# A change to a kernel

A Trainium2 kernel in Tile. Each change is traced through the code before it is run; then its result is given, and at the end why.

## The inputs

From the reference program:

~~~python
D_MODEL = 1024
BATCH = 1
SEQ = 1024
DEPTH = 1
RWKV_HEAD = 64
D_RWKV = D_MODEL // 2
N_RWKV_HEADS = D_RWKV // RWKV_HEAD
DECAY_LORA = 64
AAA_LORA = 64
GATE_LORA = 160
LN_X_EPS = 64e-5
D_CONV = D_MODEL // 2
CONV_WIDTH = 3
N_MEM = 256
N_XHEADS = 4
XHEAD_DIM = D_MODEL // N_XHEADS
D_FF = 4 * D_MODEL
RMS_EPS = 1e-6
SPLITS = (D_RWKV, D_RWKV, D_RWKV, DECAY_LORA, AAA_LORA, GATE_LORA,
          D_CONV, D_CONV, D_CONV,
          D_MODEL, D_MODEL)
D_IN = sum(SPLITS)
RWKV_COLS = 3 * D_RWKV + DECAY_LORA + AAA_LORA + GATE_LORA
kernel_name = "hybrid_rwkv7_shortconv_xattn_block"
_drawn_inputs = setup_inputs
def setup_inputs(seed: int = 0) -> dict:
    key = jax.random.key(seed)
    ks = jax.random.split(key, 32)
    it = iter(range(32))
    f32 = jnp.float32
    L = DEPTH
    def nrm(shape, scale):
        return scale * jax.random.normal(ks[next(it)], shape, f32)
    def gain(shape):
        return 1.0 + 0.05 * jax.random.normal(ks[next(it)], shape, f32)
    return {
        "x": nrm((BATCH, SEQ, D_MODEL), 1.0),
        "mem": nrm((BATCH, N_MEM, D_MODEL), 1.0),
        "norm_mix": gain((L, D_MODEL)),
        "w_in": nrm((L, D_MODEL, D_IN), D_MODEL ** -0.5),
        "b_gate": nrm((L, 2 * D_MODEL), 0.01),
        "mu_shift": jax.random.uniform(ks[next(it)], (L, RWKV_COLS), f32),
        "w0": jax.random.uniform(ks[next(it)], (L, D_RWKV), f32, -6.0, -1.0),
        "w_lora_w": nrm((L, DECAY_LORA, D_RWKV), 0.1 * DECAY_LORA ** -0.5),
        "a0": nrm((L, D_RWKV), 0.1),
        "w_lora_a": nrm((L, AAA_LORA, D_RWKV), AAA_LORA ** -0.5),
        "w_lora_g": nrm((L, GATE_LORA, D_RWKV), GATE_LORA ** -0.5),
        "k_k": 0.85 + nrm((L, D_RWKV), 0.05),
        "k_a": gain((L, D_RWKV)),
        "r_k": nrm((L, N_RWKV_HEADS, RWKV_HEAD), 0.1),
        "ln_x_w": gain((L, D_RWKV)),
        "ln_x_b": nrm((L, D_RWKV), 0.01),
        "conv_w": nrm((L, CONV_WIDTH, 1, D_CONV), CONV_WIDTH ** -0.5),
        "w_proj_a": nrm((L, D_RWKV, D_MODEL), D_RWKV ** -0.5),
        "w_proj_b": nrm((L, D_CONV, D_MODEL), D_CONV ** -0.5),
        "w_out_mix": nrm((L, D_MODEL, D_MODEL), D_MODEL ** -0.5),
        "norm_xattn": gain((L, D_MODEL)),
        "norm_mem": gain((L, D_MODEL)),
        "w_q": nrm((L, D_MODEL, D_MODEL), D_MODEL ** -0.5),
        "w_kv": nrm((L, D_MODEL, 2 * D_MODEL), D_MODEL ** -0.5),
        "w_xo": nrm((L, D_MODEL, D_MODEL), D_MODEL ** -0.5),
        "norm_mlp": gain((L, D_MODEL)),
        "w_up": nrm((L, D_MODEL, D_FF), D_MODEL ** -0.5),
        "w_down": nrm((L, D_FF, D_MODEL), D_FF ** -0.5),
        "norm_final": gain((D_MODEL,)),
    }
def setup_inputs(seed=0):
    import zlib
    import numpy as np
    out = dict(_drawn_inputs(seed))
    spreads = {}
    factors = {'b_gate': 8.0,
     'w_lora_w': 8.0,
     'a0': 6.042,
     'k_k': 4.264,
     'k_a': 4.005,
     'ln_x_w': 4.198,
     'ln_x_b': 8.0,
     'norm_xattn': 8.0,
     'norm_mem': 7.587,
     'norm_mlp': 6.105}
    for name, (base, spread) in spreads.items():
        noise = np.random.default_rng([zlib.crc32(name.encode()), seed]).standard_normal(out[name].shape)
        drawn = base * np.exp(spread * noise) if base else spread * noise
        out[name] = __import__('jax').numpy.asarray(drawn.astype(out[name].dtype))
    for name, factor in factors.items():
        out[name] = (out[name] * factor).astype(out[name].dtype)
    return out
~~~

## The kernel

This version passes the check below. Parts that the changes do not touch are left out, as marked.

~~~python
import math
from contextlib import ExitStack
import concourse.bass as bass
import concourse.tile as tile
from concourse import mybir
from concourse.masks import make_identity
from concourse._compat import with_exitstack
F32 = mybir.dt.float32
F32R = mybir.dt.float32r
AF = mybir.ActivationFunctionType
ALU = mybir.AluOpType
AX = mybir.AxisListType
PSUM = bass.MemoryType.PSUM
DRAM = bass.MemoryType.DRAM
P = 128
D = 1024
S = 1024
NB = 2
TB = 512
KD = D // P
C = 64
NCH = TB // C
HC = 512
NMEM = 256
DFF = 4096
RMS_EPS = 1e-6
LN_EPS = 64e-5
KAPPA = math.exp(-0.5)
OFF_R, OFF_K, OFF_V = 0, 512, 1024
OFF_WA, OFF_GD, OFF_CB, OFF_CC, OFF_CX, OFF_GA = 1536, 1664, 1824, 2336, 2848, 3360
VEC_ROWS = [
# ... lines 32 to 34 left out
GAPS = []
class Scheduler:
    def __init__(self, nc):
        self.nc = nc
        self.free = {"PE": 0.0, "DVE": 0.0, "ACT": 0.0, "POOL": 0.0, "SP": 0.0, "DMA": 0.0, "LD": 0.0}
        self.writes, self.reads, self.base, self.end = {}, {}, {}, {}
        self.side = []
        self.opn, self.lastidx, self.allocs, self.log = 0, {}, [], []
        global LAST
        LAST = self
    def check(self, bufs):
        import traceback
        by = {}
        for tag, key, idx, where in self.allocs:
            liv = by.setdefault(tag, [])
            liv[:] = [(k, w) for k, w in liv if self.lastidx.get(k, 0) > idx]
            if len(liv) >= bufs[tag]:
                print("SLOT CLASH", tag, "at op", idx, where, "live:", [(k, w, self.lastidx[k]) for k, w in liv])
            liv.append((key, where))
    @staticmethod
    def size(ap):
        n = 1
        for d in ap.shape[1:]:
            n *= d
        return n
    @staticmethod
    def key(ap):
        return getattr(ap, "tensor", ap).name
# ... lines 63 to 93 left out
        st = None
        for _ in range(passes):
# ... lines 96 to 101 left out
    def proxies(self):
        return (Proxy(self, "PE", self.nc.tensor), Proxy(self, "ACT", self.nc.scalar),
                Proxy(self, "DVE", self.nc.vector), Proxy(self, "POOL", self.nc.gpsimd),
                Proxy(self, "SP", self.nc.sync))
    @staticmethod
    def region(ap):
        if not hasattr(ap, "ap"):
            return 0, 1 << 40, 0, 1 << 40
        dims = ap.ap
        step = dims[0][0]
        if step == 0 or getattr(ap, "space", None) == DRAM:
            return 0, 1 << 40, 0, 1 << 40
        p0, lo = ap.offset // step, ap.offset % step
        hi = lo + 1 + sum((n - 1) * st for st, n in dims[1:])
        return p0, p0 + dims[0][1], lo, hi
    @staticmethod
    def over(a, b):
        return a[0] < b[1] and b[0] < a[1] and a[2] < b[3] and b[2] < a[3]
    def written(self, ap, eng=None):
        k, r = self.key(ap), self.region(ap)
        t = self.base.get(k, 0.0)
        for q, end, lat, e in self.writes.get(k, ()):
            if self.over(q, r) and not e == eng == "PE":
                t = max(t, end if e == eng != "POOL" else end + lat)
        return t
    def read(self, ap):
        k, r = self.key(ap), self.region(ap)
        return max([0.0] + [end for q, end in self.reads.get(k, ()) if self.over(q, r)])
# ... lines 130 to 169 left out
    def now(self):
        return self.free["PE"]
    def need(self, *tiles):
        return max(self.written(t) for t in tiles)
    def pace(self, eng, slack=0.3):
        return self.free[eng] - slack
    def spawn(self, gen, first=False):
        c = [gen, 0.0]
        if first:
            self.side.insert(0, c)
        else:
            self.side.append(c)
        return c
    def is_ready(self, c):
        return c[1]() if callable(c[1]) else c[1] <= self.now()
    def step(self, c):
        try:
            w = next(c[0])
            c[1] = self.now() if w is None else w
            return True
        except StopIteration:
            return False
    def run(self, main):
        m = [main, 0.0]
        live = True
        while live or self.side:
# ... lines 196 to 200 left out
            else:
# ... lines 202 to 206 left out
                g = m[0]
                while getattr(g, "gi_yieldfrom", None) is not None: g = g.gi_yieldfrom
                GAPS.append((max(0, min(w) - self.free["PE"]), self.free["PE"], g.gi_frame.f_code.co_name + ":" + str(g.gi_frame.f_lineno) if g.gi_frame else "end", "cond" if callable(m[1]) else "time"))
                self.free["PE"] = max(self.free["PE"], min(w))
class Proxy:
    def __init__(self, sch, name, eng):
        self.sch, self.name, self.eng = sch, name, eng
    def __getattr__(self, meth):
        fn = getattr(self.eng, meth)
        def call(*args, **kw):
            aps = [a for a in list(args) + [v for k, v in kw.items() if k != "accum_out"] if hasattr(a, "shape")]
            outs = [aps[0]] + ([kw["accum_out"]] if kw.get("accum_out") is not None else [])
            self.sch.note(self.name, "pow" if kw.get("op") == ALU.pow else meth, outs, aps[1:])
            return fn(*args, **kw)
        return call
@with_exitstack
def tile_hybrid_block(
    ctx: ExitStack, tc: tile.TileContext,
    x, mem, norm_mix, w_in, b_gate, mu_shift, w0, w_lora_w, a0, w_lora_a, w_lora_g,
    k_k, k_a, r_k, ln_x_w, ln_x_b, conv_w, w_proj_a, w_proj_b, w_out_mix, norm_xattn,
    norm_mem, w_q, w_kv, w_xo, norm_mlp, w_up, w_down, norm_final, out,
):
    nc = tc.nc
    sch = Scheduler(nc)
    PE, ACT, DVE, POOL, SP = sch.proxies()
    ctx.enter_context(tc.manual_schedule())
    cp = ctx.enter_context(tc.tile_pool(name="cp", bufs=1))
    sp = ctx.enter_context(tc.tile_pool(name="sp", bufs=1))
    pp = ctx.enter_context(tc.tile_pool(name="pp", bufs=1, space=PSUM))
    dp = ctx.enter_context(tc.tile_pool(name="dp", bufs=1, space=DRAM))
    uid = [0]
    def nm(s):
        uid[0] += 1
        return f"{s}_{uid[0]}"
    BUFS = {"H": 16, "P": 24, "wr": 2, "wh": 2, "wl": 2, "st": 4, "sh": 2, "ex": 2, "sm": 8, "s1": 4, "s2": 4, "uv": 2,
            "g": 3, "s": 2, "c": 2, "y": 1}
    slots = {}
    def slot(tag, t):
        q = slots.setdefault(tag, [])
        if len(q) == BUFS[tag]:
            old = min(q, key=lambda u: sch.end.get(u, 0.0))
            q.remove(old)
            sch.base[sch.key(t)] = sch.end.get(old, 0.0)
        q.append(sch.key(t))
        import sys as _s
        f = _s._getframe(2)
        sch.allocs.append((tag, sch.key(t), sch.opn, f"{f.f_code.co_name}:{f.f_lineno}"))
        return t
    def sb(tag, shape, dt=F32):
        return slot(tag, sp.tile(shape, dt, tag=tag, name=nm(tag), bufs=BUFS[tag]))
    def ps(tag, shape):
        return slot(tag, pp.tile(shape, F32, tag=tag, name=nm("ps" + tag), bufs=BUFS[tag]))
    held = {"n": 4}
    def hold(shape, dt=F32):
        held["n"] += 1
        return sb("P", shape, dt)
    def drop(n):
        held["n"] -= n
    def const(shape, name, dt=F32):
        return cp.tile(shape, dt, tag=name, name=name)
    def scratch(shape, name):
        return dp.tile(shape, F32, tag=name, name=name)
    def mm(o, l, r, start=True, stop=True):
        PE.matmul(o, l, r, start=start, stop=stop)
    def blk(b):
        return slice(b * TB, (b + 1) * TB)
    need, pace = sch.need, sch.pace
    pend = {"st": 0}
    def dma(dst, src, key=None):
        names = [sch.key(dst)] + (["st"] if sch.key(src).startswith("st") else [])
        def gen():
            yield need(src, dst)
            SP.dma_start(dst, src)
            for n in names:
                pend[n] -= 1
            if key is not None:
                done.add(key)
        for n in names:
            pend[n] = pend.get(n, 0) + 1
        sch.spawn(gen(), first=True)
    def settled(*ds):
        return lambda: all(pend.get(sch.key(d), 0) == 0 for d in ds)
    evs = {"n": 0}
    def room():
        return pend["st"] < 2 and evs["n"] < 2
    grow = sb("st", [KD, P])
    ACT.dma_start(grow[:], norm_mix[0].rearrange("(r c) -> r c", c=P))
    xt = {}
    for i in range(4):
        xt[i] = sb("P", [P, D])
        SP.dma_start(xt[i][:], x[0, i * P:(i + 1) * P, :])
    vrow = sb("st", [P, P])
    POOL.memset(vrow, 0.0)
    vsrc = {
        "w0": w0, "a0": a0, "kk": k_k, "ka": k_a, "rk": r_k, "lnw": ln_x_w, "lnb": ln_x_b,
        "conv": conv_w, "bg": b_gate, "nmix": norm_mix, "nx": norm_xattn, "nmem": norm_mem,
        "nmlp": norm_mlp, "nfin": norm_final, "mu": mu_shift,
    }
    vcol, row = {}, 0
    for i, (name, n) in enumerate(VEC_ROWS):
        vcol[name] = row
        src = vsrc[name]
        q = ACT
        if name == "mu":
            q.dma_start(vrow[0:14, :], src[0, 0:1792].rearrange("(r c) -> r c", c=P))
            q.dma_start(vrow[14:15, 0:32], src[0:1, 1792:1824])
        elif name == "rk":
            q.dma_start(vrow[row:row + n, :], src[0].rearrange("(r h) c -> r (h c)", h=2))
        elif name == "conv":
            q.dma_start(vrow[row:row + n, :], src[0].rearrange("w o (r c) -> (w o r) c", c=P))
        elif name == "nfin":
            q.dma_start(vrow[row:row + n, :], src.rearrange("(r c) -> r c", c=P))
        else:
            q.dma_start(vrow[row:row + n, :], src[0].rearrange("(r c) -> r c", c=P))
        row += n
    wlist = []
    def w_cols(w, c0, k0=0):
        return [(w[k0:k0 + D, c0:c0 + P].rearrange("(k p) n -> p k n", p=P), 0, KD)], [P, KD, P]
    def w_pair(wa, wb, c0):
        return [(w[:, c0:c0 + P].rearrange("(k p) n -> p k n", p=P), 4 * i, 4 * i + 4) for i, w in enumerate((wa, wb))], \
            [P, KD, P]
    def w_wide(w, k0, c0):
        return [(w[k0:k0 + 512, c0:c0 + 256].rearrange("(k p) n -> p k n", p=P), 0, 4)], [P, 4, 256]
    ws = {"raw": 0, "split": 0, "closed": 0, "next": 0, "raws": {}, "tiles": {}}
    def w_raw(i):
        raw = ws["raws"][i] = sb("wr", wlist[i][1])
        return raw
    def w_load(i, raw):
        for src, k0, k1 in wlist[i][0]:
            SP.dma_start(raw[:, k0:k1, :], src)
        ws["raw"] += 1
    def w_loads():
        for i in range(2, len(wlist)):
            yield lambda: i < ws["split"] + 2
            raw = w_raw(i)
            yield need(raw) - 0.3
            w_load(i, raw)
    def w_splits():
        for i in range(len(wlist)):
            yield lambda: i < ws["closed"] + 2 and i < ws["raw"]
            raw = ws["raws"].pop(i)
            yield need(raw) - 0.2
            hi = sb("wh", wlist[i][1], F32R)
            lo = sb("wl", wlist[i][1], F32R)
            ACT.activation(hi[:], raw[:], AF.Copy)
            yield need(hi) - 0.3
            (POOL if i < 2 else DVE).tensor_tensor(lo[:], raw[:], hi[:].bitcast(F32), op=ALU.subtract)
            ws["tiles"][i] = (hi, lo)
            ws["split"] += 1
    def w_take(out_):
        i = ws["next"]
        ws["next"] += 1
        yield lambda: i in ws["tiles"]
        out_.append(ws["tiles"].pop(i))
    def w_close():
        ws["closed"] += 1
    win = w_in[0]
    def job_off(kind, i):
        return {"r": OFF_R, "k": OFF_K, "v": OFF_V, "wa": OFF_WA, "gd": OFF_GD, "cb": OFF_CB,
                "cc": OFF_CC, "cx": OFF_CX, "ga": OFF_GA, "gb": OFF_GA + D}[kind] + i * P
    PROJ = [("wa", 0), ("k", 0), ("r", 0), ("v", 0), ("k", 1), ("r", 1), ("v", 1), ("k", 2), ("gd", 0), ("gd", 1),
# ... lines 368 to 376 left out
        wlist += [w_cols(w[0], n * P) for n in range(KD)]
    for q in range(4):
        wlist += [w_cols(w_up[0], q * D + n * P) for n in range(KD)]
        wlist += [w_cols(w_down[0], n * P, q * D) for n in range(KD)]
    for i in range(2):
        w_load(i, w_raw(i))
    for i in range(4, 8):
        xt[i] = sb("P", [P, D])
        SP.dma_start(xt[i][:], x[0, i * P:(i + 1) * P, :])
    ident = const([P, P], "ident")
    make_identity(nc, ident)
    gps = ps("y", [P, KD])
    PE.transpose(gps[:], grow[:], ident[0:KD, 0:KD])
    gmix = const([P, KD], "gmix")
    DVE.tensor_copy(gmix[:], gps[:])
    vec = const([P, P], "vec")
    def vc(name, i=0):
        c = vcol[name] + i
        return vec[:, c:c + 1]
    def vspan(name):
        n = dict(VEC_ROWS)[name]
        return vec[:, vcol[name]:vcol[name] + n]
    cv = {}
    ones1 = const([P, 1], "ones1")
    POOL.memset(ones1, 1.0)
    mhalf = const([P, 8], "mhalf")
    POOL.memset(mhalf, -0.5)
    def derived(name, src, mul, add=None):
        t = const([P, dict(VEC_ROWS)[src]], name)
        if add is None:
            POOL.tensor_scalar(t[:], vspan(src), mul, None, op0=ALU.mult)
        else:
            POOL.tensor_scalar(t[:], vspan(src), mul, add, op0=ALU.mult, op1=ALU.add)
        return t
    def constants():
        yield need(vrow)
        vps = ps("y", [P, P])
        PE.transpose(vps[:], vrow[:], ident[:])
        yield need(vps)
        DVE.tensor_copy(vec[:], vps[:])
        cv["omu"] = derived("omu", "mu", -1.0, 1.0)
        cv["hw0"] = derived("hw0", "w0", 0.5)
        cv["ha0"] = derived("ha0", "a0", 0.5)
        cv["hkk"] = derived("hkk", "kk", 0.5)
        cv["nkk"] = derived("nkk", "kk", -1.0)
        cv["hka"] = derived("hka", "ka", 0.5)
        cv["oka"] = derived("oka", "ka", -0.5, 1.0)
        cv["hbg"] = derived("hbg", "bg", 0.5)
        bd1 = const([P, 2], "bd1")
        POOL.memset(bd1, 0.0)
        POOL.memset(bd1[0:64, 0:1], 1.0)
        POOL.memset(bd1[64:128, 1:2], 1.0)
        bdo = const([P, P], "bdo")
        POOL.memset(bdo, 0.0)
        POOL.memset(bdo[0:64, 0:64], 1.0)
        POOL.memset(bdo[64:128, 64:128], 1.0)
        cmat = const([P, 2, 64], "cmat")
        POOL.memset(cmat, 0.0)
        POOL.tensor_scalar(cmat[0:64, 0, :], ident[0:64, 0:64], -1.0 / 64, None, op0=ALU.add)
        POOL.tensor_scalar(cmat[64:128, 1, :], ident[64:128, 64:128], -1.0 / 64, None, op0=ALU.add)
        msk = const([P, P], "msk")
        POOL.memset(msk, 1.0)
        POOL.affine_select(msk[0:64, 0:64], msk[0:64, 0:64], pattern=[[1, 64]], compare_op=ALU.is_gt,
                           fill=0.0, base=0, channel_multiplier=-1)
        POOL.affine_select(msk[0:64, 64:128], msk[0:64, 64:128], pattern=[[1, 64]], compare_op=ALU.is_ge,
                           fill=0.0, base=0, channel_multiplier=-1)
        POOL.tensor_copy(msk[64:128, :], msk[0:64, :])
        rst = const([P, 4, C], "rst")
        POOL.memset(rst, 1.0)
        POOL.memset(rst[:, :, 0:1], 0.0)
        cv.update(bd1=bd1, bdo=bdo, cmat=cmat, msk=msk, rst=rst)
        done.add("cv")
# ... lines 449 to 459 left out
    done = set()
    def until(*keys):
        return lambda: all(k in done for k in keys)
    def split(hi, lo, src, hi_eng=None, lo_eng=None):
        if hi_eng is DVE:
            DVE.tensor_copy(hi, src)
        else:
            ACT.activation(hi, src, AF.Copy)
        (lo_eng or DVE).tensor_tensor(lo, src, hi.bitcast(F32), op=ALU.subtract)
    def mm3(o, wh, wl, xh, xl, start, stop):
        mm(o, wh, xh, start, False)
        mm(o, wh, xl, False, False)
        mm(o, wl, xh, False, stop)
    def mm3y(o, wh, wl, xh, xl, start, stop):
        mm(o, wh, xh, start, False)
        yield
        mm(o, wh, xl, False, False)
        yield
        mm(o, wl, xh, False, stop)
        yield
    def two(t):
        return [t[:, blk(b)] for b in range(NB)]
    def gemm(jobs, xh, xl, evac, key=None, scale=None):
        for i in range(0, len(jobs), 2):
            pair = []
            for t in jobs[i:i + 2]:
                w = []
                yield from w_take(w)
                pair.append((t, w[0]))
            for b in range(NB):
                if i == 0:
                    os_ = [ps(t, [P, TB]) for t in (("g", "y") if key == "h" and b else ("g", "g"))]
                    for k in range(KD):
                        if key is not None:
                            yield until((key, b, k))
                        for (t, (wh, wl)), o in zip(pair, os_):
                            yield need(wl, xl[k][b])
                            yield from mm3y(o[:], wh[:, k, :], wl[:, k, :], xh[k][b], xl[k][b], k == 0, k == KD - 1)
                    if b == NB - 1:
                        for _ in pair:
                            w_close()
                    for (t, _), o in zip(pair, os_):
                        if scale is not None:
                            yield until((scale, b))
                        yield room
                        evac(t, b, o)
                    continue
                for t, (wh, wl) in pair:
                    o = ps("g", [P, TB])
                    yield need(wl, o)
                    for k in range(KD):
                        yield from mm3y(o[:], wh[:, k, :], wl[:, k, :], xh[k][b], xl[k][b], k == 0, k == KD - 1)
                    if b == NB - 1:
                        w_close()
                    if scale is not None:
                        yield until((scale, b))
                    yield room
                    evac(t, b, o)
    def rstd_of(ss, n, scale, eps):
        m = sb("sm", [P, 8])
        DVE.tensor_scalar(m[:, :n], ss, scale, eps, op0=ALU.mult, op1=ALU.add)
        r = sb("sm", [P, 8])
        POOL.tensor_tensor(r[:, :n], m[:, :n], mhalf[:, :n], op=ALU.pow)
        return r
    def over_partitions(r, dst):
        yield need(r)
        o = ps("s", [P, TB])
        for i in range(4):
            mm(o[:, i * P:(i + 1) * P], r[:, i:i + 1].to_broadcast([P, P]), ident[:])
        yield need(o)
        ACT.activation(dst, o[:], AF.Copy)
    def gained(hi, lo, x_, g):
        ACT.activation(hi, x_, AF.Copy, scale=g)
        DVE.scalar_tensor_tensor(lo, x_, g, hi.bitcast(F32), op0=ALU.mult, op1=ALU.subtract)
    def ss_add(acc, b, n, X, tag="ex"):
        if n == 0:
            acc[b] = sb(tag, [P, TB])
            ACT.activation(acc[b][:], X, AF.Square)
        else:
            q = sb("st", [P, TB])
            ACT.activation(q[:], X, AF.Square)
            DVE.tensor_tensor(acc[b][:], acc[b][:], q[:], op=ALU.add)
    def mean_square(acc):
        o = ps("s", [P, 4])
        for i in range(4):
            mm(o[:, i:i + 1], acc[:, i * P:(i + 1) * P], ones1[:])
        return o
    hh_ = [sb("H", [P, S], F32R) for _ in range(KD)]
    hl_ = [sb("H", [P, S], F32R) for _ in range(KD)]
    hh, hl = [two(t) for t in hh_], [two(t) for t in hl_]
    X = [sb("P", [P, S]) for _ in range(KD)]
    Rt = sb("P", [P, NB, TB])
    def x_stage(b, tags):
        if b:
            yield until(("r1", 0))
        xs = [xt[4 * b + i] for i in range(4)]
        for k0 in range(0, KD, len(tags)):
            o = [ps(t, [P, TB]) for t in tags]
            for i in range(4):
                yield need(xs[i])
                for k in range(len(tags)):
                    PE.transpose(o[k][:, i * P:(i + 1) * P], xs[i][:, (k0 + k) * P:(k0 + k + 1) * P], ident[:])
                yield
            for k in range(len(tags)):
                yield max(pace("DVE", 1.0), need(o[k]))
                n, xk = k0 + k, X[k0 + k][:, blk(b)]
                ACT.activation(hh[n][b], o[k][:], AF.Copy, scale=gmix[:, n:n + 1])
                if k % 2:
                    ACT.activation(xk, o[k][:], AF.Copy)
                DVE.scalar_tensor_tensor(hl[n][b], o[k][:], gmix[:, n:n + 1], hh[n][b].bitcast(F32),
                                         op0=ALU.mult, op1=ALU.subtract)
                if k % 2 == 0:
                    DVE.tensor_copy(xk, o[k][:])
                done.add(("h", b, n))
        done.add(("x", b))
        ss = sb("sm", [P, 8])
        for i in range(4):
            ACT.activation(xs[i][:], xs[i][:], AF.Square, accum_out=ss[:, i:i + 1])
        r = rstd_of(ss[:, :4], 4, 1.0 / D, RMS_EPS)
        yield from over_partitions(r, Rt[:, b])
        done.add(("r1", b))
        for k in range(KD):
            dma(d_x[k * P:(k + 1) * P, blk(b)], X[k][:, blk(b)], ("xd", b, k))
    prevs, lora = {}, {}
    def load_lora():
        raw = sb("st", [P, HC])
        SP.dma_start(raw[0:64, :], w_lora_w[0])
        SP.dma_start(raw[64:128, :], w_lora_a[0])
        t = sb("P", [P, 2, HC], F32R)
        yield need(raw)
# ... lines 590 to 592 left out
        done.add(("lw", "wa"))
        for i, (n, r0) in enumerate(((128, 0), (32, 128))):
            raw = sb("st", [P, HC])
            SP.dma_start(raw[0:n, :], w_lora_g[0, r0:r0 + n, :])
            t = sb("P", [P, 2, HC], F32R)
            yield need(raw)
# ... lines 599 to 601 left out
    def shift_evac(o, b, mi, t):
        s = sb("sh", [P, TB + 1])
        DVE.tensor_tensor(s[:, 1:TB + 1], o[:], Rt[:, b], op=ALU.mult)
        if b == 0:
            POOL.memset(s[:, 0:1], 0.0)
        else:
            POOL.tensor_copy(s[:, 0:1], prevs[t][:, 0:1])
        yield need(s)
        yield until("cv")
        a = sb("st", [P, TB])
        ACT.activation(a[:], s[:, 1:TB + 1], AF.Copy, scale=cv["omu"][:, mi:mi + 1])
        if b == 0:
            last = sb("s1", [P, 2])
            POOL.tensor_copy(last[:, 0:1], s[:, TB:TB + 1])
            prevs[t] = last
        yield max(need(a), pace("DVE"))
        DVE.scalar_tensor_tensor(a[:], s[:, 0:TB], vc("mu", mi), a[:], op0=ALU.mult, op1=ALU.add)
        return a
    def lora_side(name, parts, b, dst, fin):
        yield until(("x", 1))
        for j in range(4):
            o2 = ps("c", [P, TB])
            cs = slice(j * P, (j + 1) * P)
            for m, ((lh, ll, p0, p1), xh_, xl_) in enumerate(parts):
                yield need(xl_, ll)
                mm3(o2[:], lh[p0:p1, cs], ll[p0:p1, cs], xh_[p0:p1, :], xl_[p0:p1, :], m == 0, m == len(parts) - 1)
            yield need(o2)
            yield room
            z = sb("st", [P, TB])
            fin(z, o2, j)
            dma(dst[cs, blk(b)], z[:], (name, j, b))
    def wa_side(wh, wl, b):
        def fin_w(z, o2, j):
            ACT.activation(z[:], o2[:], AF.Tanh, scale=0.5, bias=cv["hw0"][:, j:j + 1])
            DVE.tensor_scalar(z[:], z[:], 0.5, 0.5, op0=ALU.mult, op1=ALU.add)
        def fin_a(z, o2, j):
            ACT.activation(z[:], o2[:], AF.Tanh, scale=0.5, bias=cv["ha0"][:, j:j + 1])
        yield until(("lw", "wa"))
        yield from lora_side("w", [(lora["w", 0], wh, wl)], b, d_sw, fin_w)
        yield from lora_side("a", [(lora["a", 0], wh, wl)], b, d_ta, fin_a)
        drop(1)
    def gd_side(tiles, b):
        def fin(z, o2, j):
            ACT.activation(z[:], o2[:], AF.Copy)
        yield until(("lw", "g"))
        yield from lora_side("g", [(lora["g", m], tiles[m][:, 0], tiles[m][:, 1]) for m in range(2)], b, d_g, fin)
        drop(2)
    def proj_evac(t, b, o):
        g = proj_stream(t, b, o)
        evs["n"] += 1
        c = sch.spawn(g, first=True)
        if not sch.step(c):
            sch.side.remove(c)
    def proj_stream(t, b, o):
        kind, i = t
        if kind in "rkv":
            mi = "rkv".index(kind) * 4 + i
            q = yield from shift_evac(o, b, mi, t)
            dma(d_rkv["rkv".index(kind)][i * P:(i + 1) * P, blk(b)], q[:], (kind, i, b))
        elif kind == "wa":
            q = yield from shift_evac(o, b, 12, t)
            yield need(q)
# ... lines 664 to 681 left out
        elif kind in ("ga", "gb"):
            gi = (0 if kind == "ga" else 8) + i
            z = sb("st", [P, TB])
# ... lines 685 to 689 left out
            z = sb("st", [P, TB])
# ... lines 691 to 707 left out
            y = sb("st", [P, TB])
# ... lines 709 to 711 left out
                DVE.scalar_tensor_tensor(y[:], u[:, m:m + TB], vc("conv", 4 * m + i), y[:], op0=ALU.mult, op1=ALU.add)
# ... lines 713 to 716 left out
            z = sb("st", [P, TB])
# ... lines 718 to 720 left out
    HALF = (slice(0, 64), slice(64, 128))
    state = {}
    open_s = {"n": 0}
    def take_s():
        yield lambda: open_s["n"] < BUFS["s"]
        open_s["n"] += 1
    def give_s():
        open_s["n"] -= 1
    def c3(ap):
        return ap.rearrange("p (c t) -> p c t", c=NCH)
    def rows(ap, n):
        return ap.rearrange("p (o n) -> p o n", o=1).to_broadcast([64, n, ap.shape[-1]])
    def wkv_prepare(w):
# ... lines 734 to 736 left out
        rk_ = sb("P", [P, 2, TB])
        r, k = rk_[:, 0, :], rk_[:, 1, :]
        vs_ = sb("P", [P, 2, TB])
        v, sw = vs_[:, 0, :], vs_[:, 1, :]
        ta_ = sb("P", [P, 2, TB])
# ... lines 742 to 747 left out
        tm_ = sb("P", [P, 2, TB])
# ... lines 749 to 759 left out
        ACT.activation(em, cum, AF.Exp, scale=KAPPA)
        yield need(ex)
        pc = sb("sm", [P, 8])
        DVE.tensor_copy(pc[:], ex[:, :, C])
        w["pc"] = pc
        ACT.activation(sq, k, AF.Square, scale=vc("kk", j))
        T1 = [sb("P", [P, NCH, 2 * C]) for _ in range(2)]
        w["T1"] = T1
        BK = sb("P", [P, NCH, 2 * C])
# ... lines 769 to 773 left out
        for h in range(2):
            H = HALF[h]
# ... lines 776 to 790 left out
        d2 = sb("sm", [P, 8])
# ... lines 792 to 797 left out
        nx_ = sb("P", [P, 2, TB])
        qb_ = sb("P", [P, 2, TB])
        NT, XT = c3(nx_[:, 0, :]), c3(nx_[:, 1, :])
        QZ, bv = c3(qb_[:, 0, :]), qb_[:, 1, :]
        w["nx"], w["NT"], w["QZ"], w["XT"], w["bv"] = nx_, NT, QZ, XT, bv
        def evac_products(o, q, h):
            H, O = HALF[h], HALF[1 - h]
            c4 = slice(4 * q, 4 * q + 4)
            yield max(pace("DVE"), need(o))
            DVE.tensor_tensor(NT[H, c4, :], o[H, :, 0:C],
                              d2[H, c4].rearrange("p (c o) -> p c o", o=1).to_broadcast([64, 4, C]), op=ALU.mult)
            yield pace("DVE")
            DVE.tensor_tensor(T1[h][O, c4, :], o[O], rows(msk[O], 4), op=ALU.mult)
            yield pace("DVE")
            DVE.tensor_tensor(QZ[H, c4, :], o[H, :, C:2 * C], rows(msk[H, C:2 * C], 4), op=ALU.mult)
            give_s()
# ... lines 814 to 835 left out
        SV = sb("P", [P, NCH, 2, C])
# ... lines 837 to 842 left out
        for h in range(2):
            O = HALF[1 - h]
# ... lines 845 to 848 left out
        POOL.tensor_tensor(ta, ta, k, op=ALU.mult)
        yield max(pace("DVE"), need(ta_))
        DVE.scalar_tensor_tensor(sq, r, vc("rk", j), ta, op0=ALU.mult, op1=ALU.mult)
# ... lines 852 to 858 left out
    def wkv_relayout(w):
        dn = dp.tile([4, NCH, 32, 32], F32, tag="dn", name=nm("dn"), bufs=2)
        for h in range(2):
            for d in range(2):
                r0 = h * 64 + d * 32
                SP.dma_start(dn[d * 2 + h].rearrange("c s t -> s c t"), w["NT"][r0:r0 + 32, :, d * 32:d * 32 + 32])
        Lb = sb("P", [P, 32, 32])
        for g in range(4):
            SP.dma_start(Lb[32 * g:32 * g + 32], dn[:].rearrange("e c s t -> (e c) s t"))
        w["Lb"] = Lb
    def wkv_invert(w):
# ... lines 870 to 873 left out
        XN, HT = xn_[:, :, 0:32], xn_[:, :, 32:64]
# ... lines 875 to 888 left out
        dz = dp.tile([32, 8, 4, 32], F32, tag="dz", name=nm("dz"), bufs=2)
# ... lines 890 to 918 left out
    def wkv_chain(w):
# ... lines 920 to 927 left out
        Y = ps("y", [P, TB])
        def fill(c):
            UV = sb("uv", [P, 2, C])
            for h in range(2):
                POOL.tensor_copy(UV[HALF[1 - h], h, :], SV[HALF[1 - h], c, h, :])
            return UV
        nxt = fill(0)
        for c in range(NCH):
            UV = nxt
# ... lines 937 to 943 left out
            if not last or b == 0:
                s0 = sb("s2", [P, C])
                for h in range(2):
                    H = HALF[h]
# ... lines 948 to 957 left out
            if not last or b == 0:
# ... lines 959 to 961 left out
                for h in range(2):
                    H = HALF[h]
                    mm(os_[H, :], BKt[:, c, h, :], UV[:, h, :])
                for h in range(2):
                    H = HALF[h]
                    DVE.scalar_tensor_tensor(state[j][H, :] if last else SV[H, c + 1, h, :], os_[H], pc[H, c:c + 1],
                                             s0[H, :], op0=ALU.mult, op1=ALU.add)
            for h in range(2):
                H = HALF[h]
# ... lines 971 to 993 left out
        DVE.scalar_tensor_tensor(ys, ys, vc("lnw", j), o[:], op0=ALU.mult, op1=ALU.mult)
        yield pace("DVE")
        DVE.scalar_tensor_tensor(ys, ys, vc("lnb", j), w["bv"], op0=ALU.add, op1=ALU.add)
# ... lines 997 to 999 left out
    ORDER = [(0, 0), (1, 0), (0, 1), (1, 1), (2, 0), (3, 0), (2, 1), (3, 1)]
    windows = {}
    def wkv_prepares():
        yield until(*[("xd", b, k) for b in range(NB) for k in range(KD)])
        for i, (j, b) in enumerate(ORDER):
            w = windows[i] = {"j": j, "b": b}
            yield until(*[(n, j, b) for n in "krvwa"])
            yield lambda: held["n"] + 10 <= BUFS["P"]
            held["n"] += 10
            print('PREP',i,round(sch.now()))
            yield from wkv_prepare(w)
            print('PREPEND',i,round(sch.now()))
            drop(3)
            done.add(("prep", i))
    def wkv_inverts():
        for i in range(len(ORDER)):
            yield until(("prep", i))
            print('INV',i,round(sch.now()))
            yield from wkv_invert(windows[i])
            print('INVEND',i,round(sch.now()))
            drop(1)
            done.add(("win", i))
    def wkv_chains():
        yield until(*[(n, j, 1) for j in range(4) for n in "wag"])
        drop(3)
        for i in range(len(ORDER)):
            yield until(("win", i))
            print('CHAIN',i,round(sch.now()))
            yield from wkv_chain(windows[i])
            print('CHAINEND',i,round(sch.now()))
            done.add(("chain", i))
# ... lines 1031 to 1037 left out
        mt = [sb("P", [P, D]) for _ in range(2)]
        junk = sb("P", [P, D])
        ss = sb("sm", [P, 8])
# ... lines 1041 to 1073 left out
            z = sb("st", [P, NMEM])
# ... lines 1075 to 1089 left out
                z = sb("st", [P, 256])
# ... lines 1091 to 1104 left out
                hi, lo = sb("P", [P, S], F32R), sb("P", [P, S], F32R)
# ... lines 1106 to 1118 left out
    def gate_loads():
        yield until("proj")
        for n in range(KD):
            for name, goff in (("b", 8), ("a", 0)):
                yield lambda: thn["n"] < 4
                yield until(("tg", goff + n, 0), ("tg", goff + n, 1))
                thn["n"] += 1
                t = sb("P", [P, S])
                SP.dma_start(t[:], d_tg[(goff + n) * P:(goff + n + 1) * P, :])
                th[name, n] = t
    def merge(mgh, mgl):
        for n in range(KD):
# ... lines 1131 to 1152 left out
            thn["n"] -= 2
    def norm_side(acc, b, dst, key, power):
        yield need(acc[b])
        o = mean_square(acc[b])
# ... lines 1157 to 1160 left out
            m, r = sb("sm", [P, 8]), sb("sm", [P, 8])
# ... lines 1162 to 1164 left out
        dst[b] = sb("ex", [P, TB])
        yield from over_partitions(r, dst[b][:])
        done.add((key, b))
    def resid_gemm(xh_, xl_, d_old, gname, d_new, key, res, rtag, first=None, power=-0.5):
        Xn = []
        acc, res["r"] = {}, {}
        def loads():
            yield settled(d_old)
            for n in range(KD):
                if first is not None:
                    yield until(*first(n))
                t = sb("P", [P, S])
                SP.dma_start(t[:], d_old[n * P:(n + 1) * P, :])
                Xn.append(t)
        sch.spawn(loads())
        def evac(n, b, o):
            if n == 0 and b == 0:
                h_ = [sb(rtag, [P, S], F32R) for _ in range(KD)]
                l_ = [sb(rtag, [P, S], F32R) for _ in range(KD)]
                res["h"], res["l"] = [two(t) for t in h_], [two(t) for t in l_]
            xn = Xn[n][:, blk(b)]
            DVE.tensor_tensor(xn, o[:], xn, op=ALU.add)
            gained(res["h"][n][b], res["l"][n][b], xn, vc(gname, n))
            done.add((key, b, n))
            ss_add(acc, b, n, xn)
            if d_new is not None:
                dma(d_new[n * P:(n + 1) * P, blk(b)], xn)
            if n == KD - 1:
                sch.spawn(norm_side(acc, b, res["r"], key + "r", power))
        yield from gemm(list(range(KD)), xh_, xl_, evac, key="o" if first is not None else None)
        res["X"] = Xn
    qs, kvs, os_h, os_l = {}, {}, {}, {}
    att = {"tiles": 0, "probs": 0, "H": 0}
    def att_load(hd):
        kv = []
        for src in (d_kt[hd * 256:(hd + 1) * 256, :], d_vm[:, hd * 256:(hd + 1) * 256]):
            raw = sb("st", [P, 2, 256])
            SP.dma_start(raw[:], src.rearrange("(a p) n -> p a n", p=P))
            t = sb("P", [P, 2, 2, 256], F32R)
            yield need(raw)
            split(t[:, 0], t[:, 1], raw[:])
            kv.append(t)
        kvs[hd] = kv
# ... lines 1208 to 1215 left out
        mx = sb("sm", [P, 8])
# ... lines 1217 to 1226 left out
        att["tiles"] -= 1
        done.add(("pt", hd, b, i))
    def att_out(hd, b, pr):
        vt = kvs[hd][1]
        th_, tl_ = sb("H", [P, 2, TB], F32R), sb("H", [P, 2, TB], F32R)
        for d in range(2):
# ... lines 1233 to 1235 left out
            for m in range(2):
                yield from mm3y(o[:], vt[:, 0, m, d * P:(d + 1) * P], vt[:, 1, m, d * P:(d + 1) * P],
                                pr[m][:, 0], pr[m][:, 1], m == 0, m == 1)
            if d == 1:
# ... lines 1240 to 1245 left out
    def att_queue():
        yield settled(d_kt, d_vm)
        yield from att_load(0)
        for hd in range(4):
            for b in range(NB):
                yield until(("q", hd, b))
                yield lambda: hd in kvs
                pt = [ps("c", [P, TB]) for _ in range(2)]
                for i in range(4):
                    yield lambda: att["tiles"] < 2
                    att["tiles"] += 1
                    sch.spawn(att_tile(hd, b, i, pt), first=True)
                yield until(*[("pt", hd, b, i) for i in range(4)])
                yield lambda: att["probs"] < 2
                att["probs"] += 1
# ... lines 1261 to 1263 left out
                    t = sb("P", [P, 2, TB], F32R)
# ... lines 1265 to 1267 left out
                sch.spawn(att_out(hd, b, pr), first=True)
                if b == 0 and hd < 3:
                    if hd > 0:
                        yield until(("o", 1, 2 * hd - 1))
                    sch.spawn(att_load(hd + 1))
    def attention(h2):
        for hd in range(4):
            if hd > 1:
                yield until(("pt", hd - 2, 1, 3))
            for b in range(NB):
                qs[hd, b] = (sb("H", [P, 2, TB], F32R), sb("H", [P, 2, TB], F32R))
            def q_evac(i, b, o):
                qh, ql = qs[hd, b]
                t = sb("st", [P, TB])
                DVE.tensor_tensor(t[:], o[:], h2["r"][b][:], op=ALU.mult)
                split(qh[:, i], ql[:, i], t[:])
                if i == 1:
                    done.add(("q", hd, b))
            yield from gemm([0, 1], h2["h"], h2["l"], q_evac, key="h2" if hd == 0 else None, scale="h2r")
    def final(acc, b, X3):
        r = []
        for i in range(4):
            t0 = b * TB + i * P
            y = sb("P", [P, D])
# ... lines 1292 to 1301 left out
            for h in range(2):
                yield need(o[h], r)
                of = o[h][:].rearrange("p a b -> p (a b)")
                yf = y[:, h * 512:(h + 1) * 512]
                if h:
                    ACT.activation(yf, of, AF.Copy, scale=r[:, i:i + 1])
                else:
                    DVE.tensor_scalar(yf, of, r[:, i:i + 1], None, op0=ALU.mult)
                dma(out[0, t0:t0 + P, h * 512:(h + 1) * 512], yf)
    def main():
        sch.spawn(w_splits())
        sch.spawn(x_stage(0, "gggsscc" + "y"))
        yield until(("h", 0, KD - 1))
        sch.spawn(x_stage(1, "sscc"))
        sch.spawn(constants())
        sch.spawn(w_loads())
        sch.spawn(load_lora())
        sch.spawn(wkv_chains())
        sch.spawn(wkv_inverts())
        sch.spawn(wkv_prepares())
        sch.spawn(mem_prep())
        sch.spawn(merge_loads())
        sch.spawn(gate_loads())
        yield from gemm(PROJ, hh, hl, proj_evac, key="h", scale="r1")
        done.add("proj")
        print('PROJEND',round(sch.now()))
        yield from mem_kv()
        print('MEMEND',round(sch.now()))
        mgh = [two(sb("H", [P, S], F32R)) for _ in range(KD)]
        mgl = [two(sb("H", [P, S], F32R)) for _ in range(KD)]
        yield from merge(mgh, mgl)
        h2 = {}
        yield from resid_gemm(mgh, mgl, d_x, "nx", d_x2, "h2", h2, "P")
        sch.spawn(att_queue())
        yield from attention(h2)
        h3 = {}
        def first(n):
            return [("o", 0, 7)] if n < 2 else [("o", 1, 7)]
        yield from resid_gemm(os_h, os_l, d_x2, "nmlp", None, "h3", h3, "P", first, -1.0)
        X3, acc = h3["X"], {}
        for q in range(4):
            uh_ = [sb("H", [P, S], F32R) for _ in range(KD)]
            ul_ = [sb("H", [P, S], F32R) for _ in range(KD)]
            uh, ul = [two(t) for t in uh_], [two(t) for t in ul_]
            def up_evac(n, b, o):
                t = sb("st", [P, TB])
                ACT.activation(t[:], o[:], AF.Relu)
                POOL.tensor_tensor(t[:], t[:], t[:], op=ALU.mult)
                split(uh[n][b], ul[n][b], t[:])
                done.add(("u", q, b, n))
            yield from gemm(list(range(KD)), h3["h"], h3["l"], up_evac, key="h3" if q == 0 else None)
            def down_evac(n, b, o):
                xn = X3[n][:, blk(b)]
                t = sb("st", [P, TB])
                DVE.tensor_tensor(t[:], o[:], h3["r"][b][:], op=ALU.mult)
                DVE.tensor_tensor(xn, t[:], xn, op=ALU.add)
                if q == 3:
                    ss_add(acc, b, n, xn, "sh")
                    ACT.activation(xn, xn, AF.Copy, scale=vc("nfin", n))
                    if n == KD - 1:
                        sch.spawn(final(acc, b, X3))
            yield from gemm(list(range(KD)), uh, ul, down_evac, scale="h3r")
    sch.run(main())
    sch.check(BUFS)
    import collections
    for lo in range(0, 2400, 200):
        d = collections.Counter(); n = collections.Counter()
        for g, t, wh, k in GAPS:
            if lo <= t < lo + 200:
                d[wh, k] += g; n[wh, k] += 1
        print("GAPS", lo, [(k, round(v, 1), n[k]) for k, v in d.most_common(9) if v > .4])
    print("PLANNED", sch.free)
_INS = ["x", "mem", "norm_mix", "w_in", "b_gate", "mu_shift", "w0", "w_lora_w", "a0", "w_lora_a", "w_lora_g",
        "k_k", "k_a", "r_k", "ln_x_w", "ln_x_b", "conv_w", "w_proj_a", "w_proj_b", "w_out_mix", "norm_xattn",
        "norm_mem", "w_q", "w_kv", "w_xo", "norm_mlp", "w_up", "w_down", "norm_final"]
_OUTS = [((1, S, D), "float32")]
def kernel(**inputs):
# ... lines 1379 to 1385 left out
    for name in _INS:
        a = _np.ascontiguousarray(inputs[name])
        arrays[f"in_{name}_dram"] = a
        args.append(nc.dram_tensor(f"in_{name}_dram", a.shape, _mybir.dt.from_np(a.dtype), kind="ExternalInput").ap())
    for i, (shape, dtype) in enumerate(_OUTS):
        dt = _mybir.dt.from_np(_np.dtype(dtype))
        args.append(nc.dram_tensor(f"out_{i}_dram", shape, dt, kind="ExternalOutput").ap())
    with _tile.TileContext(nc) as tc:
        tile_hybrid_block(tc, *args)
    r = _run(nc, [arrays], core_ids=[0])
    got = tuple(r.results[0][f"out_{i}_dram"] for i in range(len(_OUTS)))
    return got[0]
~~~

## The check

Each version is built for the chip and then run in the instruction-level simulator with its race detector on. The run must end, and the outputs must be finite and agree with the reference within bounds. A version can fail by a data race, a semaphore race, a deadlock, NaN or inf, wrong values, a read of memory that it has not written, or a refusal by the build. The simulator fills memory that was never written with NaN and refuses most reads of bytes that still belong to an earlier tile. Tile gives a tile its slot at its first write; tiles of one tag take their slots in the order in which the code first writes them, while other ready work may be reordered; a deadlock over slots is found when the kernel is built.

## Change 1, to the kernel above

~~~diff
--- before.py
+++ after.py
@@ -480,50 +480,52 @@
     def two(t):
         return [t[:, blk(b)] for b in range(NB)]
     def gemm(jobs, xh, xl, evac, key=None, scale=None):
-        for i in range(0, len(jobs), 2):
+        def finish(t, b, o):
+            if scale is not None:
+                yield until((scale, b))
+            yield room
+            evac(t, b, o)
+        start = 0
+        if key is not None:
+            start = 2
             pair = []
-            for t in jobs[i:i + 2]:
+            for t in jobs[:2]:
                 w = []
                 yield from w_take(w)
                 pair.append((t, w[0]))
             for b in range(NB):
-                if i == 0:
-                    os_ = [ps(t, [P, TB]) for t in (("g", "y") if key == "h" and b else ("g", "g"))]
-                    for k in range(KD):
-                        if key is not None:
-                            yield until((key, b, k))
-                        for (t, (wh, wl)), o in zip(pair, os_):
-                            yield need(wl, xl[k][b])
-                            yield from mm3y(o[:], wh[:, k, :], wl[:, k, :], xh[k][b], xl[k][b], k == 0, k == KD - 1)
-                    if b == NB - 1:
-                        for _ in pair:
-                            w_close()
-                    for (t, _), o in zip(pair, os_):
-                        if scale is not None:
-                            yield until((scale, b))
-                        yield room
-                        evac(t, b, o)
-                    continue
-                for t, (wh, wl) in pair:
-                    o = ps("g", [P, TB])
-                    yield need(wl, o)
-                    for k in range(KD):
+                os_ = [ps(t, [P, TB]) for t in (("g", "y") if key == "h" and b else ("g", "g"))]
+                for k in range(KD):
+                    yield until((key, b, k))
+                    for (t, (wh, wl)), o in zip(pair, os_):
+                        yield need(wl, xl[k][b])
                         yield from mm3y(o[:], wh[:, k, :], wl[:, k, :], xh[k][b], xl[k][b], k == 0, k == KD - 1)
-                    if b == NB - 1:
+                if b == NB - 1:
+                    for _ in pair:
                         w_close()
-                    if scale is not None:
-                        yield until((scale, b))
-                    yield room
-                    evac(t, b, o)
+                for (t, _), o in zip(pair, os_):
+                    yield from finish(t, b, o)
+        for t in jobs[start:]:
+            w = []
+            yield from w_take(w)
+            wh, wl = w[0]
+            for b in range(NB):
+                o = ps("g", [P, TB])
+                yield need(wl, o)
+                for k in range(KD):
+                    yield from mm3y(o[:], wh[:, k, :], wl[:, k, :], xh[k][b], xl[k][b], k == 0, k == KD - 1)
+                if b == NB - 1:
+                    w_close()
+                yield from finish(t, b, o)
     def rstd_of(ss, n, scale, eps):
         m = sb("sm", [P, 8])
         DVE.tensor_scalar(m[:, :n], ss, scale, eps, op0=ALU.mult, op1=ALU.add)
         r = sb("sm", [P, 8])
         POOL.tensor_tensor(r[:, :n], m[:, :n], mhalf[:, :n], op=ALU.pow)
         return r
-    def over_partitions(r, dst):
+    def over_partitions(r, dst, tag="s"):
         yield need(r)
-        o = ps("s", [P, TB])
+        o = ps(tag, [P, TB])
         for i in range(4):
             mm(o[:, i * P:(i + 1) * P], r[:, i:i + 1].to_broadcast([P, P]), ident[:])
         yield need(o)
@@ -551,7 +553,7 @@
     Rt = sb("P", [P, NB, TB])
     def x_stage(b, tags):
         if b:
-            yield until(("r1", 0))
+            yield until(("h", 0, KD - 1))
         xs = [xt[4 * b + i] for i in range(4)]
         for k0 in range(0, KD, len(tags)):
             o = [ps(t, [P, TB]) for t in tags]
@@ -576,7 +578,7 @@
         for i in range(4):
             ACT.activation(xs[i][:], xs[i][:], AF.Square, accum_out=ss[:, i:i + 1])
         r = rstd_of(ss[:, :4], 4, 1.0 / D, RMS_EPS)
-        yield from over_partitions(r, Rt[:, b])
+        yield from over_partitions(r, Rt[:, b], "s" if b else "g")
         done.add(("r1", b))
         for k in range(KD):
             dma(d_x[k * P:(k + 1) * P, blk(b)], X[k][:, blk(b)], ("xd", b, k))
@@ -1311,7 +1313,6 @@
     def main():
         sch.spawn(w_splits())
         sch.spawn(x_stage(0, "gggsscc" + "y"))
-        yield until(("h", 0, KD - 1))
         sch.spawn(x_stage(1, "sscc"))
         sch.spawn(constants())
         sch.spawn(w_loads())
~~~

### Trace

1. The diff, hunk by hunk.
 - `gemm`: the paired first trip now runs only if `key` is not None. All other jobs run singly with one `w_take` each. It touches "wh"/"wl" (2 slots each), "g" (3 banks) and "y" (1 bank).
 - `over_partitions` gains `tag`; its [128, 512] F32 tile is one 2 KiB bank.
 - `x_stage`: stage 1 waits for `("h", 0, 7)` instead of `("r1", 0)`.
 - `x_stage`: the stage 0 broadcast moves from "s" to "g".
 - `main`: `yield until(("h", 0, KD - 1))` goes. Everything spawned below it, and the first `gemm`, may now start at once.

2. `gemm` without a key. For `down_evac`, eight jobs run, start = 0. Each trip takes one (hi, lo) pair, makes two "g" tiles in turn and calls `w_close()` once after b = 1. Closes per job: 1, total 8, as before. Split 2 waits for `i < ws["closed"] + 2`, that is closed = 1, which job 0 delivers. No stall. `start` is also the name of a parameter of `mm3y`, but in a different function; inside `gemm` the start flag is passed as `k == 0`. With q > 0 the up GEMM has no key, and its `xl` tiles are complete from before.

3. `gemm` with a key. PROJ job 0 and job 1 form the pair, then `jobs[2:]` follow. `attention` passes `[0, 1]`: for hd = 0 the pair runs and `jobs[2:]` is empty. For hd = 1..3 key is None and two single jobs run. Each evacuates i = 0, b = 0, then i = 0, b = 1, then i = 1. `done.add(("q", hd, b))` happens at i == 1, after `qh[:, 0]` was written. Both `qs[hd, b]` exist before the GEMM. For `resid_gemm` after `merge`, key is None: `evac` makes its tiles at n == 0, b == 0, which still comes first. Closed by `if n == 0 and b == 0:`.

4. The "g" bank for the broadcast. Stage 0 holds g0, g1, g2; then the GEMM's two tiles; then the broadcast tile. At most the two accumulators and the broadcast are live: 3 banks. The accumulators are evacuated only after `until((scale, b))`, with scale "r1", which needs the broadcast. Does the broadcast need an accumulator released first? It has the third bank, once g2 is read, and g2 is read before `("h", 0, 2)`. The next "g" tile, for b = 1, is written after both evacuations have been called. No cycle here.

5. The GEMM's first writes against g1 and g2 of stage 0. `yield until((key, b, k))` with k = 0 allows a write once g0 is read. The second accumulator wants g1. All transposes of stage 0 are already issued by then (the evacuation loop follows the `for i in range(4)` loop), so the reads of g1 depend on no later PE work. The PE can stand and ACT and DVE go on. Moreover both weight splits must be issued first, and their loads follow `xt[0..3]` on the queue. This is tight in program order but not a cycle on the engines.

6. Stage 1 and the "s"/"c" banks. Its tiles are made after `until(("h", 0, KD - 1))`, when all eight stage 0 banks have had their last read issued. `xt[4..7]` are loaded before `main`. The old `r1` wait also protected the "s" use by the stage 0 broadcast; that is now in "g". Closed by the new tag.

7. `constants()` and the "y" bank. `BUFS` has "y": 1. Stage 0 takes `"gggsscc" + "y"`, so o[7] is the one "y" tile, written by transposes i = 0..3 and read last, in the k = 7 trip. `constants` does:
 `yield need(vrow)`
 `vps = ps("y", [P, P])`
 `PE.transpose(vps[:], vrow[:], ident[:])`
 `yield need(vps)`
 `DVE.tensor_copy(vec[:], vps[:])`
 Before, it was spawned only after `("h", 0, 7)`, so o[7] had been read. Stage 1 got its own `until`; `constants` got none. What still holds it back? Only the estimated time of `vrow`.

8. When is `vrow` ready? `xt[0..3]`, 512 KiB each, are issued on SP; the `vrow` rows are small DMAs on ACT, some sixteen. The Trainium skill's page on DMA says that all issuing queues run on the same 16 DMA engines and interleave, with roughly 2 µs fixed per DMA. `xt[0]` lands after about 3 to 4 µs and opens o[7] through transpose i = 0; `xt[3]` lands near 8 µs. Eight evacuations of [128, 512] follow, each with one or two DVE operations of about 0.6 µs or more, so o[7] closes near 15 µs. Small rows issued alongside would land between those times. The time model in `note` is left out, so the exact instant cannot be fixed.

9. Case A, `vrow` ready between transposes i = 0 and i = 3. PE order: o[7] part, `vps`, rest of o[7]. The `vps` transpose wants the sole "y" bank, which is free only after ACT and DVE have read o[7]; these need the later transposes, queued behind `vps` on PE. That is a cycle.

10. Case B, `vrow` ready in the evacuation loop, before k = 7. `vps` waits for o[7]'s readers. `slot` puts `sch.base` of `vps` at the end so far noted for the old tile, so `need(vps)` comes soon, and `DVE.tensor_copy(vec[:], vps[:])` is issued before the DVE operations of k = 7. DVE then waits for `vps`, `vps` for the "y" bank, and the bank for a DVE read queued behind. Another cycle. `sch.check` would only print a clash; it orders nothing.

11. Case C, `vrow` ready before `xt[0]`, or after the k = 7 reads and before the GEMM's own "y" tile for b = 1 is first written: no cycle. Before is unlikely with `xt[0]` issued first. After is possible if the model charges the small DMAs one by one.

12. Remaining spawns. `load_lora` makes "st" tiles; the third `raw` reuses `grow`, read before `main`. `shift_evac` waits for "cv" before its "st" tile, so `vrow` is not waited on in a ring. `w_loads` is held by `ws["split"]`. `mem_prep` and `merge_loads` are partly left out; nothing is concluded from them.

13. Weighing. The GEMM rewrite and the "g" broadcast close. The open fault is `constants` entering the single "y" bank while stage 0 holds it; most of the likely arrival window leads to a cycle over that slot, found at build. Against this stands only the unseen DMA timing. The forecast is a deadlock.

Verdict before the run: it deadlocks (chance of passing: 36 in 100).

### Result

The version deadlocked.

~~~text
DeadlockException: Deadlock detected!
Tile psy_51_213 (needed by I-214, InstMatmult from kernel.py::220) is waiting for a slot of tag 'y' of pool 'pp' (bufs=1); all of that tag's slots are held by psy_46_167.
Tile wr_52_256 (needed by I-257, InstDMACopy from kernel.py::220) is waiting for a slot of tag 'wr' of pool 'sp' (bufs=2); all of that tag's slots are held by wr_7_96, wr_8_98.
If the tiles on a line above must be live at the same time, raise bufs= for their tag or give some of them another tag.
  line 1394, in kernel: with _tile.TileContext(nc) as tc:
~~~

## Trying a fix

Steps 7 to 10 of the trace found this: psy_51 is the tile vps of constants(), psy_46 is o[7] of stage 0, and tag 'y' has bufs=1. The wr_52 line likely follows from the same stall. constants() needs its own wait for stage 0.

~~~diff
--- before.py
+++ after.py
@@ -410,4 +410,5 @@
         return t
     def constants():
+        yield until(("h", 0, KD - 1))
         yield need(vrow)
         vps = ps("y", [P, P])
~~~

With the wait, every read of o[7] is issued before vps is first written, so the single 'y' bank is released by work that does not stand behind vps. The GEMM's own 'y' tile for b = 1 must still come after vps; it waits for ("r1", 0) and ("h", 1, 0), and the failing build shows vrow ready early. The left-out lines of mem_prep and merge_loads, now started sooner, are the remaining risk, and a smaller one. Chance of passing: 79 in 100.

The patched version passed the check.

The run confirms that the added wait removes the deadlock; the patched version was not run on a chip. The patch cures the fault and keeps every hunk of the change. It gives up only the early start of `constants()`, whose memsets and mask need no "y" bank. No printed wait puts `vps` before the GEMM's own "y" tile at b = 1; that order rests on `need(vrow)`. The forecast's risk over `mem_prep` and `merge_loads` was a guess at left-out lines.

## Why change 1 failed

The deciding rule comes from the message and the code: on in-order queues, when all of a tag's slots are held, the reads that free at least one of them, and the work that these reads need, must not stand behind the new tile's first write or behind an instruction that waits for the new tile. In the first kernel the line removed from `main` kept it for `vps`, because the key `("h", 0, KD - 1)` is added after all three reads of `o[7]`, two on ACT and one on DVE, are issued.

On a chip. The build stops while the instructions are being ordered, so no program exists and nothing reaches a chip.

The trace in hindsight. Step 7 decided it, by listing what the removed `yield until` had guarded and finding that `constants()` kept only `need(vrow)`. Steps 9 and 10 gave the two possible cycles.

The first result settles step 8's doubt as far as needed: `vrow` counted as ready before `o[7]` was fully read, so case C did not occur. Steps 8, 10 and 11 rested on the left-out time model in `note`. The trace did not foresee the second line, over tag "wr", but that line names no separate fault: the patch leaves `w_loads` and `w_splits` as they were, and the build passes. The patched version keeps the edits of steps 4 to 6 and passes, so the check found no fault in them.

To carry over. When a wait is removed from a function that spawns several generators, list every generator below it. For each tile whose tag may have no free slot, check that at least one slot can come free without it: the reads that free that slot, and the work that these reads need, must not be queued behind the new tile's first write or behind an instruction that waits for the new tile. A tag with one slot is the tightest case. A wait moved into one generator does not cover the others.
